# A change to a kernel

A Trainium2 kernel in Tile. Each change is traced through the code before it is run; then its result is given, and at the end why.

## The inputs

From the reference program:

~~~python
D_MODEL = 2048
BATCH = 1
SEQ = 256
DEPTH = 2
N_HEADS_MLA = 16
QK_NOPE_DIM = 128
QK_ROPE_DIM = 64
V_HEAD_DIM = 128
Q_LORA_RANK = 512
KV_LORA_RANK = 512
ROPE_THETA = 10000.0
Q_BLOCK = 128
LRU_WIDTH = D_MODEL
LRU_HEADS = 16
LRU_BLOCK = LRU_WIDTH // LRU_HEADS
CONV_WIDTH = 4
LRU_C = 8.0
D_FF = 4 * D_MODEL
PLE_DIM = 256
EPS = 1e-6
IN_SPLITS = (Q_LORA_RANK, KV_LORA_RANK + QK_ROPE_DIM, LRU_WIDTH, LRU_WIDTH, D_MODEL, D_MODEL)
D_IN = Q_LORA_RANK + KV_LORA_RANK + QK_ROPE_DIM + 2 * LRU_WIDTH + 2 * D_MODEL
kernel_name = 'hybrid_mla_rglru_gated_parallel'
_drawn_inputs = setup_inputs
def setup_inputs(seed: int = 0) -> dict:
    key = jax.random.key(seed)
    ks = jax.random.split(key, 26)
    f32 = jnp.float32
    def nrm(k, shape, fan_in):
        return jax.random.normal(k, shape, f32) * (fan_in ** -0.5)
    def gain(k, shape):
        return 1.0 + 0.02 * jax.random.normal(k, shape, f32)
    u = jax.random.uniform(ks[13], (DEPTH, LRU_WIDTH), f32, minval=0.9, maxval=0.999)
    a0 = u ** (1.0 / LRU_C)
    lru_lambda = jnp.log(a0) - jnp.log1p(-a0)
    return {
        'x': jax.random.normal(ks[0], (BATCH, SEQ, D_MODEL), f32),
        'p': jax.random.normal(ks[1], (DEPTH, BATCH, SEQ, PLE_DIM), f32),
        'positions': jnp.broadcast_to(jnp.arange(SEQ, dtype=jnp.int32)[None, :], (BATCH, SEQ)),
        'g_mix': gain(ks[2], (DEPTH, D_MODEL)),
        'w_in': nrm(ks[3], (DEPTH, D_MODEL, D_IN), D_MODEL),
        'g_q': gain(ks[4], (DEPTH, Q_LORA_RANK)),
        'w_qb': nrm(ks[5], (DEPTH, Q_LORA_RANK, N_HEADS_MLA * (QK_NOPE_DIM + QK_ROPE_DIM)), Q_LORA_RANK),
        'g_kv': gain(ks[6], (DEPTH, KV_LORA_RANK)),
        'w_kvb': nrm(ks[7], (DEPTH, KV_LORA_RANK, N_HEADS_MLA * (QK_NOPE_DIM + V_HEAD_DIM)), KV_LORA_RANK),
        'conv_w': nrm(ks[8], (DEPTH, CONV_WIDTH, LRU_WIDTH), CONV_WIDTH),
        'conv_b': 0.01 * jax.random.normal(ks[9], (DEPTH, LRU_WIDTH), f32),
        'w_a': nrm(ks[10], (DEPTH, LRU_HEADS, LRU_BLOCK, LRU_BLOCK), LRU_BLOCK),
        'b_a': 0.01 * jax.random.normal(ks[11], (DEPTH, LRU_WIDTH), f32),
        'w_x': nrm(ks[12], (DEPTH, LRU_HEADS, LRU_BLOCK, LRU_BLOCK), LRU_BLOCK),
        'b_x': 0.01 * jax.random.normal(ks[14], (DEPTH, LRU_WIDTH), f32),
        'lru_lambda': lru_lambda,
        'w_out': nrm(ks[15], (DEPTH, D_MODEL, D_MODEL), D_MODEL),
        'g_mlp': gain(ks[16], (DEPTH, D_MODEL)),
        'w_up': nrm(ks[17], (DEPTH, D_MODEL, D_FF), D_MODEL),
        'w_down': nrm(ks[18], (DEPTH, D_FF, D_MODEL), D_FF),
        'g_ple': gain(ks[19], (DEPTH, D_MODEL)),
        'w_ple_gate': nrm(ks[20], (DEPTH, D_MODEL, D_MODEL), D_MODEL),
        'w_ple_proj': nrm(ks[21], (DEPTH, PLE_DIM, D_MODEL), PLE_DIM),
        'g_final': gain(ks[22], (D_MODEL,)),
    }
def setup_inputs(seed=0):
    import zlib
    import numpy as np
    out = dict(_drawn_inputs(seed))
    spreads = {}
    factors = {'g_mix': 5.135,
     'g_q': 8.0,
     'g_kv': 8.0,
     'conv_b': 3.309,
     'b_a': 8.0,
     'b_x': 8.0,
     'g_ple': 8.0,
     'g_final': 2.817}
    for name, (base, spread) in spreads.items():
        noise = np.random.default_rng([zlib.crc32(name.encode()), seed]).standard_normal(out[name].shape)
        drawn = base * np.exp(spread * noise) if base else spread * noise
        out[name] = __import__('jax').numpy.asarray(drawn.astype(out[name].dtype))
    for name, factor in factors.items():
        out[name] = (out[name] * factor).astype(out[name].dtype)
    return out
~~~

## The kernel

This version passes the check below. Parts that the changes do not touch are left out, as marked.

~~~python
import math
from collections import deque
from contextlib import ExitStack, nullcontext
from fractions import Fraction
import concourse.bass as bass
import concourse.tile as tile
from concourse import mybir
from concourse._compat import with_exitstack
from concourse.masks import make_causal_mask, make_identity
F32 = mybir.dt.float32
F32R = mybir.dt.float32r
I32 = mybir.dt.int32
AF = mybir.ActivationFunctionType
ALU = mybir.AluOpType
PSUM = bass.MemoryType.PSUM
P = 128
S = 256
D = 2048
KT = D // P
DEPTH = 2
HEADS = 16
GROUPS = HEADS // 2
D_FF = 8192
CHUNKS = D_FF // D
EPS = 1e-6
ROPE_HALF = 32
THETA = 10000.0
SCALE = 192.0 ** -0.5
NEG = -1.0e30
GELU_C = math.sqrt(2.0 / math.pi)
ROUND = 12582912.0
PC = {}
# ... lines 33 to 39 left out
NPC = _c
HALVES_PER_LAYER = 2 * (4 + 4 + 1 + GROUPS * 10 + 16 + CHUNKS * 32 + 18)
_PI = Fraction(
# ... lines 43 to 58 left out
def _centered(x):
    x = x - math.floor(x)
    return x - 1 if x > Fraction(1, 2) else x
@with_exitstack
def trunk_kernel(ctx: ExitStack, tc: tile.TileContext, xT, pT, pos, par, gfin, invf, wu, out, cfg):
    nc = tc.nc
    const = ctx.enter_context(tc.tile_pool(name="const", bufs=1))
    wraw = ctx.enter_context(tc.tile_pool(name="wraw", bufs=cfg.get("raw", 6)))
    wsp = ctx.enter_context(tc.tile_pool(name="wsp", bufs=cfg.get("sp", 3)))
    tmp = ctx.enter_context(tc.tile_pool(name="tmp", bufs=cfg.get("tmp", 6)))
    att = ctx.enter_context(tc.tile_pool(name="att", bufs=1))
    tiny = ctx.enter_context(tc.tile_pool(name="tiny", bufs=4))
    banks = {
        t: (ctx.enter_context(tc.tile_pool(name=f"ps_{t}", bufs=n, space=PSUM)), n)
        for t, n in (("mm", 3), ("s", 2), ("t", 1), ("o", 1), ("r", 1))
    }
    V, A, T, G = nc.vector, nc.scalar, nc.tensor, nc.gpsimd
    def f(ap):
        return ap.bitcast(F32)
# ... lines 78 to 80 left out
    LA, PD = cfg.get("la", 2), cfg.get("pd", 8)
    def load(h):
        t = wraw.tile([P, 1024], F32, tag="raw", name=f"raw{h}")
        nc.sync.dma_start(out=t, in_=wu[h])
        raws[h] = t
    def load_to(h):
        while nxt["dma"] <= min(h, n_halves - 1):
            load(nxt["dma"])
            nxt["dma"] += 1
    E = {"P": 0.0, "V": 0.0, "A": 0.0, "G": 0.0}
    LATENCY = 0.12
    def split_half(h):
        load_to(h)
        src = raws.pop(h)
        hi = wsp.tile([P, 1024], F32R, tag="hi", name=f"hi{h}")
        lo = wsp.tile([P, 1024], F32R, tag="lo", name=f"lo{h}")
        A.activation(hi, src, AF.Copy)
        E["A"] = max(E["A"], E["P"]) + 0.95
        work(E["A"] + LATENCY - 0.3, E["A"])
        V.tensor_tensor(out=lo, in0=src, in1=f(hi), op=ALU.subtract)
        E["V"] = max(E["V"], E["A"] + LATENCY) + 1.14
        halves[h] = (hi, lo, E["V"] + LATENCY)
    jobs, done = [], {}
    WINDOW = cfg.get("window", 2600) / 1000.0
    STALL = cfg.get("stall", 1000) / 1000.0
    class Job:
        def __init__(self, keys, rank, deps, steps):
            self.keys, self.rank, self.deps, self.steps = keys, rank, deps, deque(steps)
            self.ready = E["P"]
        def start(self):
            if self.deps:
                if any(d not in done for d in self.deps):
                    return None
                self.ready = max([self.ready] + [done[d] for d in self.deps])
                self.deps = ()
            eng = self.steps[0][0]
            return max(E[eng], self.ready + LATENCY)
        def step(self, start):
            eng, cost, fn = self.steps.popleft()
            fn()
            E[eng] = self.ready = start + cost
            if not self.steps:
                jobs.remove(self)
                for k in self.keys:
                    done[k] = self.ready
        def force(self):
            for d in self.deps:
                for j in jobs:
                    if d in j.keys:
                        j.force()
                        break
            while self.steps:
                self.step(self.start())
    def later(key, *steps, deps=(), rank=1, also=()):
        job = Job((key, *also), rank, deps, steps)
        at = len(jobs)
        while at and jobs[at - 1].rank > rank:
            at -= 1
        jobs.insert(at, job)
    def need(key):
        if key not in done:
            next(j for j in jobs if key in j.keys).force()
        E["P"] = max(E["P"], done[key] + LATENCY)
    def work(until_v, until_a):
        until = {"V": until_v, "A": until_a, "G": until_v}
        while True:
            best = None
            for j in jobs:
                at = j.start()
                if at is None:
                    continue
                eng = j.steps[0][0]
                idle = at - E[eng]
                if at < until[eng] and (idle < 0.02 or at < E["P"] + STALL) and (best is None or idle < best[0] - 0.02):
                    best = (idle, at, j)
                    if idle < 0.02:
                        break
            if best is None:
                return
            best[2].step(best[1])
    def half():
        h = nxt["used"]
        nxt["used"] += 1
        while nxt["half"] <= min(h + min(LA, max(h - 1, 0)), n_halves - 1):
            split_half(nxt["half"])
            nxt["half"] += 1
        load_to(h + PD)
        work(E["P"] + WINDOW + 0.9, E["P"] + WINDOW)
        hi, lo, at = halves.pop(h)
        E["P"] = max(E["P"], at)
        return hi, lo
    def mm3(o, wh, wl, ah, al, start, stop):
        T.matmul(o, lhsT=wh, rhs=ah, start=start, stop=False)
        T.matmul(o, lhsT=wh, rhs=al, start=False, stop=False)
        T.matmul(o, lhsT=wl, rhs=ah, start=False, stop=stop)
        E["P"] += 0.328
    def mm_half(ps, act, s):
        hi, lo = half()
        for kk in range(8):
            k = 8 * s + kk
            need((act[1], k))
            c = slice(kk * P, (kk + 1) * P)
            both = act[0][:, k].rearrange("p a s -> p (a s)")
            if k == 15:
                T.matmul(ps[:, 0:S], lhsT=lo[:, c], rhs=act[0][:, k, 0, :], start=False, stop=False)
            T.matmul(ps, lhsT=hi[:, c], rhs=both, start=k == 0, stop=k == 15)
            if k < 15:
                T.matmul(ps[:, 0:S], lhsT=lo[:, c], rhs=act[0][:, k, 0, :], start=False, stop=False)
            E["P"] += 0.325
    readers = {}
    def bank(tag, name, key):
        pool, bufs = banks[tag]
        last = readers.setdefault(tag, [])
        if len(last) >= bufs:
            need(last[-bufs])
        last.append(key)
        return pool.tile([P, 512], F32, tag=tag, name=name)
    def mm_bank(name, key):
        return bank("mm", name, key)
    def mm_tile(name, key, act):
        ps = mm_bank(name, key)
        for i in range(2):
            mm_half(ps, act, i)
        return ps
    def mm_tiles(name, act, hooks=(), crossed=False):
        ps = []
        for i in range(4):
            t, s = (i % 2, i // 2) if crossed else (i // 2, i % 2)
            if s == 0:
                ps.append(mm_bank(f"{name}_{t}", (name, t)))
            mm_half(ps[t], act, s)
            if s == 1:
                yield t, ps[t]
            if i < len(hooks) and hooks[i] is not None:
                hooks[i]()
    def plus(o, ps):
        d = {}
        def copy():
            d["o"] = o()
            A.activation(d["o"], ps[:, S:512], AF.Copy)
        def add():
            V.tensor_tensor(out=d["o"], in0=ps[:, 0:S], in1=d["o"], op=ALU.add)
        return ("A", 0.27, copy), ("V", 0.36, add)
    def mm_pair(name, act, to, hooks=(), crossed=False):
        d = {}
        def part(t):
            if t == 0:
                d["t"] = to()
            return d["t"][:, t * S:(t + 1) * S]
        for t, ps in mm_tiles(name, act, hooks, crossed):
            later((name, t), *plus(lambda t=t: part(t), ps), deps=((name, 0),) if t else (), rank=-1)
        return d, ((name, 0), (name, 1))
    def dup(r, n=2):
        return r.unsqueeze(1).to_broadcast([P, n, S])
    def wide(t):
        return t.rearrange("p (a s) -> p a s", s=S)
    def t512(name):
        return tmp.tile([P, 512], F32, tag="t", name=name)
    def t256(name):
        return tmp.tile([P, S], F32, tag="h", bufs=cfg.get("tmp2", 3), name=name)
    x = const.tile([P, KT, S], F32, name="x")
    bufA, bufB = (const.tile([P, KT, 2, S], F32R, name=n) for n in ("bufA", "bufB"))
    parT = const.tile([P, DEPTH * NPC], F32, name="parT")
    gf = const.tile([P, KT], F32, name="gf")
    nc.sync.dma_start(out=parT, in_=par)
    nc.sync.dma_start(out=x[:, 0:2, :], in_=xT[:, 0:2, :])
    load_to(0)
    for c in (slice(2, 4), slice(4, 8), slice(8, 12), slice(12, 16)):
        nc.sync.dma_start(out=x[:, c, :], in_=xT[:, c, :])
        if c.start == 4:
            load_to(1)
    nc.sync.dma_start(out=gf, in_=gfin)
    def param(l, n, i=0, w=1):
        c, _ = PC[n]
        c += l * NPC + i
        return parT[:, c:c + w]
    ident = const.tile([P, P], F32, name="ident")
    make_identity(nc, ident)
    ones = const.tile([P, P], F32, name="ones")
    V.memset(ones, 1.0)
    power = const.tile([P, 4], F32, name="power")
    G.memset(power, -0.5)
    mask = const.tile([P, S], F32, name="mask")
    V.memset(mask[:, 0:P], 0.0)
    make_causal_mask(nc, mask[:, P:S], NEG)
    perm = const.tile([P, P], F32, name="perm")
    G.memset(perm, 0.0)
    for j in range(4):
        o = -32 if j % 2 == 0 else 32
        G.affine_select(
            out=perm[:, 32 * j:32 * j + 32], in_=perm[:, 32 * j:32 * j + 32],
            compare_op=ALU.not_equal, fill=-1.0 if j % 2 == 0 else 1.0,
            base=-32 * j + o, pattern=[[-1, 32]], channel_multiplier=1,
        )
    ropeC = const.tile([P, S], F32, name="ropeC")
    ropeS = const.tile([P, S], F32, name="ropeS")
    def rope_tables():
        fr = const.tile([P, 1], F32, name="invf")
        nc.sync.dma_start(out=fr, in_=invf)
        slots = []
        for n, tag in enumerate(("xch", "xcl", "vh", "vl")):
            w = att.tile([P, 512], F32, tag=tag, name=f"rope_w{n}")
            slots += [w[:, 0:S], w[:, S:512]]
# ... lines 284 to 286 left out
        def ts(*a, **kw):
            ops.append(("V", 0.21, lambda: V.tensor_scalar(*a, **kw)))
        def tt(*a, **kw):
            ops.append(("V", 0.35, lambda: V.tensor_tensor(*a, **kw)))
        def rounded(o, src, by):
            ts(out=o, in0=src, scalar1=by, scalar2=ROUND, op0=ALU.mult, op1=ALU.add)
            ts(out=o, in0=o, scalar1=ROUND, scalar2=None, op0=ALU.subtract)
        def less(o, src, kk, c):
            ops.append(("V", 0.35, lambda: V.scalar_tensor_tensor(out=o, in0=kk, scalar=-c, in1=src, op0=ALU.mult, op1=ALU.add)))
        ops.append(("V", 0.21, lambda: V.tensor_copy(ang, posi.bitcast(I32))))
        ts(out=ang, in0=ang, scalar1=fr, scalar2=None, op0=ALU.mult)
        rounded(p2, ang, 2.0 ** -20)
# ... lines 299 to 324 left out
        ts(out=k2, in0=k2, scalar1=-1.0, scalar2=math.pi / 2, op0=ALU.mult, op1=ALU.add)
        ops.append(("A", 1.0, lambda: A.activation(ropeS, k, AF.Sin)))
        ops.append(("A", 1.0, lambda: A.activation(ropeC, k2, AF.Sin)))
        later("rope", *ops, rank=1)
    cl = const.tile([P, DEPTH, 16], F32, name="cl")
    cl2 = const.tile([P, DEPTH, 16], F32, name="cl2")
    hba = const.tile([P, DEPTH, 16], F32, name="hba")
    hbx = const.tile([P, DEPTH, 16], F32, name="hbx")
    def lru_constants():
        work_ = t512("lru_c")
        used = [0]
        def t():
            used[0] += 2 * 16
            return work_[:, used[0] - 32:used[0]].rearrange("p (l n) -> p l n", l=DEPTH)
        def both(n):
            c = PC[n][0]
            return parT.rearrange("p (l n) -> p l n", l=DEPTH)[:, :, c:c + 16]
        lam = both("lam")
        neg, mx, ab, w, d, s, s2, acc = (t() for _ in range(8))
        ops = []
        def ts(out, in0, a, b=None, op0=ALU.mult, op1=ALU.add):
            kw = {} if b is None else {"op1": op1}
            ops.append(("V", 0.09, lambda: V.tensor_scalar(out=out, in0=in0, scalar1=a, scalar2=b, op0=op0, **kw)))
        def tt(out, in0, in1, op=ALU.mult):
            ops.append(("V", 0.1, lambda: V.tensor_tensor(out=out, in0=in0, in1=in1, op=op)))
        ts(hba, both("b_a"), 0.5)
        ts(hbx, both("b_x"), 0.5)
        ts(neg, lam, -1.0)
        ts(mx, neg, 0.0, op0=ALU.max)
        tt(ab, lam, neg, ALU.max)
        ops.append(("A", 0.2, lambda: A.activation(w, ab, AF.Exp, scale=-1.0)))
        ts(d, w, 2.0, op0=ALU.add)
        ops.append(("V", 0.3, lambda: V.reciprocal(ab, d)))
        tt(s, w, ab)
        tt(s2, s, s)
        ts(acc, s2, 1.0 / 17, 1.0 / 15)
        for n in (13, 11, 9, 7, 5, 3, 1):
            tt(acc, acc, s2)
            ts(acc, acc, 1.0 / n, op0=ALU.add)
        tt(acc, acc, s)
        ops.append(("V", 0.1, lambda: V.scalar_tensor_tensor(out=s2, in0=acc, scalar=2.0, in1=mx, op0=ALU.mult, op1=ALU.add)))
        ts(cl, s2, -4.0)
        ts(cl2, s2, -2.0)
        later("lru_c", *ops)
    class Norm:
        def __init__(self, name, n, parts=1, before=None):
            self.name, self.n, self.parts, self.before = name, n, parts, before
            self.acc, self.adds, self.extra = [None] * parts, [[] for _ in range(parts)], []
            self.tiles = {}
        def squares(self, key, src, i=0, deps=(), rank=1, last=False):
            self.adds[i].append(key)
            d = {}
            def square():
                if self.acc[i] is None:
                    d["sq"] = self.acc[i] = const.tile([P, 512], F32, tag="nacc", bufs=2, name=f"nacc_{self.name}_{i}")
                    d["first"] = True
                else:
                    d["sq"] = t512(f"sq_{self.name}")
                A.activation(d["sq"], src(), AF.Square)
            def add():
                if "first" not in d:
                    V.tensor_tensor(out=self.acc[i], in0=self.acc[i], in1=d["sq"], op=ALU.add)
            def fold():
                a = self.acc[i]
                V.tensor_tensor(out=a[:, 0:S], in0=a[:, 0:S], in1=a[:, S:512], op=ALU.add)
            later(key, ("A", 0.52, square), ("V", 0.6, add), deps=deps, rank=0 if last else rank)
            if last:
                later((self.name, "fold", i), ("V", 0.35, fold), deps=tuple(self.adds[i]), rank=0)
        def tile_squares(self, key, src, deps=(), rank=1):
            self.extra.append(key)
            def square():
                self.tiles[key] = t256(f"sq_{self.name}_{len(self.tiles)}")
                A.activation(self.tiles[key], src(), AF.Square)
            later(key, ("A", 0.3, square), deps=deps, rank=rank)
        def root(self, spread=True, where="r"):
            for i in range(self.parts):
                need((self.name, "fold", i))
            ms = bank(where, f"ms_{self.name}", (self.name, "y"))
            w = 2 * self.parts
            for i in range(self.parts):
                for j in range(2):
                    for n, key in enumerate([None] + self.extra):
                        if n:
                            need(key)
                        src = self.tiles[key] if n else self.acc[i]
                        T.matmul(
                            ms[:, 2 * i + j:2 * i + j + 1], lhsT=src[:, j * P:(j + 1) * P], rhs=ones[:, 0:1],
                            start=n == 0, stop=n == len(self.extra),
                        )
            E["P"] += 0.3 * w
            work = tiny.tile([P, 16], F32, tag="nt", bufs=2, name=f"nt_{self.name}")
            used = [0]
            def t():
                used[0] += w
                return work[:, used[0] - w:used[0]]
            v, y = t(), t()
            ops, src = [], ms[:, 0:w]
            def by_parts(o):
                return o.rearrange("p (n j) -> p n j", j=2)
            if self.before is not None:
                need((self.before.name, "y"))
                b, b2 = self.before.y, t()
                bb, bb2 = (o[:, 0:2].unsqueeze(1).to_broadcast([P, self.parts, 2]) for o in (b, b2))
                ops.append(("V", 0.07, lambda: V.tensor_tensor(out=b2[:, 0:2], in0=b, in1=b, op=ALU.mult)))
                ops.append(("V", 0.07, lambda: V.tensor_tensor(out=by_parts(v), in0=by_parts(ms[:, 0:w]), in1=bb2, op=ALU.mult)))
                src = v
            ops += [
                ("V", 0.07, lambda: V.tensor_scalar(out=v, in0=src, scalar1=1.0 / self.n, scalar2=EPS, op0=ALU.mult, op1=ALU.add)),
                ("G", 0.3 + 0.15 * w, lambda: G.tensor_tensor(out=y, in0=v, in1=power[:, 0:w], op=ALU.pow)),
            ]
            if self.before is not None:
                ops.append(("V", 0.07, lambda: V.tensor_tensor(out=by_parts(y), in0=by_parts(y), in1=bb, op=ALU.mult)))
            self.y = y
            def diagonals():
                self.dg = t512(f"dg_{self.name}")
                for i in range(w):
                    V.tensor_scalar(
                        out=self.dg[:, i * P:(i + 1) * P], in0=ident, scalar1=self.y[:, i:i + 1], scalar2=None, op0=ALU.mult,
                    )
            later((self.name, "y"), *ops, rank=-1)
            if spread:
                later((self.name, "dg"), ("V", 0.15 * w, diagonals), deps=((self.name, "y"),), rank=-1)
        def spread(self):
            need((self.name, "dg"))
            rb = bank("o", f"rb_{self.name}", (self.name, "R"))
            w = 2 * self.parts * P
            T.matmul(rb[:, 0:w], lhsT=ones, rhs=self.dg[:, 0:w], start=True, stop=True)
            E["P"] += 0.9 if w > S else 0.45
            def copy():
                if self.parts == 1:
                    self.R = const.tile([P, S], F32, tag="R", name=f"R_{self.name}")
                else:
                    self.R = t512(f"R_{self.name}")
                A.activation(self.R, rb[:, 0:w], AF.Copy)
            later((self.name, "R"), ("A", 0.3, copy), rank=0)
        def factor(self):
            return ((self.name, "R"),)
    def pair_of(buf, p):
        return buf[:, 2 * p:2 * p + 2, :].rearrange("p a s -> p (a s)")
    def parts(buf, p):
        return tuple(buf[:, 2 * p:2 * p + 2, w, :] for w in range(2))
    def x_split(pair, dst, l, gname, deps=(), rank=1):
        ts = [(param(l, gname, t), x[:, t, :], dst[0][:, t, 0, :], dst[0][:, t, 1, :]) for t in (2 * pair, 2 * pair + 1)]
        def high(t):
            g, src, h, lo = ts[t]
            A.activation(h, src, AF.Copy, scale=g)
        def low(t):
            g, src, h, lo = ts[t]
            V.scalar_tensor_tensor(out=lo, in0=src, scalar=g, in1=f(h), op0=ALU.mult, op1=ALU.subtract)
        for t in range(2):
            later((dst[1], 2 * pair + t), ("A", 0.4, lambda t=t: high(t)), ("V", 0.4, lambda t=t: low(t)), deps=deps[t:t + 1] if len(deps) > 1 else deps, rank=rank)
    PT = tuple(att.tile([P, 512], F32R, name=f"pt_{w}") for w in ("hi", "lo"))
    for w in PT:
        V.memset(f(w[:, 0:P]), 0.0)
    xbuf = att.tile([P, 2, 260], F32, name="xbuf")
    V.memset(xbuf[:, :, 0:4], 0.0)
    def split_steps(d, name, src, tag, cols=512):
        def high():
            d["src"] = src()
            for w in "hl":
                d[w] = att.tile([P, cols], F32R, name=f"{name}{w}", tag=f"{tag}{w}")
            A.activation(d["h"], d["src"], AF.Copy)
        def low():
            V.tensor_tensor(out=d["l"], in0=d["src"], in1=f(d["h"]), op=ALU.subtract)
        return ("A", 0.5 if cols > S else 0.3, high), ("V", 0.6 if cols > S else 0.35, low)
    def rotated(name, y, tag, where="r"):
        sw = bank(where, f"sw_{name}", ("rot", name))
        T.matmul(sw[:, 0:S], lhsT=perm, rhs=y, start=True, stop=True)
        d = {}
        def turn():
            t1, t2 = t256(f"t1_{name}"), t256(f"t2_{name}")
            V.tensor_tensor(out=t1, in0=y, in1=ropeC, op=ALU.mult)
            V.tensor_tensor(out=t2, in0=sw[:, 0:S], in1=ropeS, op=ALU.mult)
            V.tensor_tensor(out=t1, in0=t1, in1=t2, op=ALU.add)
            d["t"] = t1
        later(("rot", name), ("V", 1.1, turn), *split_steps(d, f"{tag}{name}", lambda: d["t"], tag, S), rank=0)
        return d
    BOUNDARY = {0: lambda n: (None, None, None, n.root), 1: lambda n: (None, None, n.spread)}
    def mixer(l, u, mg, norm):
        nl = Norm(f"c{l}", 512, 2, norm)
        raw, cn, late = {}, {}, []
        def dest(i, pr):
            raw[i, pr] = att.tile([P, 512], F32, tag="qk"[i] + "hl"[pr], name=f"raw{i}{pr}_{l}")
            return raw[i, pr]
# ... lines 509 to 518 left out
        def evac_kr():
            kr["y"] = att.tile([P, S], F32, tag="oT", name=f"ykr_{l}")
            return kr["y"]
# ... lines 522 to 526 left out
        def normed():
            def steps(i, pr):
                d = {}
                def scale():
                    if i not in cn:
                        cn[i] = tuple(att.tile([P, 4, S], F32R, name=f"c{i}{w}_{l}", tag=f"c{i}{w}") for w in ("hi", "lo"))
                    d["v"] = raw[i, pr]
                    for t in range(2):
                        V.scalar_tensor_tensor(
                            out=d["v"][:, t * S:(t + 1) * S], in0=d["v"][:, t * S:(t + 1) * S],
                            scalar=param(l, ("g_q", "g_kv")[i], 2 * pr + t), in1=nl.R[:, i * S:(i + 1) * S],
                            op0=ALU.mult, op1=ALU.mult,
                        )
                def high():
                    A.activation(pair_of(cn[i][0], pr), d["v"], AF.Copy)
                def low():
                    V.tensor_tensor(out=pair_of(cn[i][1], pr), in0=d["v"], in1=f(pair_of(cn[i][0], pr)), op=ALU.subtract)
                return ("V", 0.8, scale), ("A", 0.52, high), ("V", 0.6, low)
# ... lines 545 to 547 left out
        def rot_kr():
            need("rope")
            need(("kr", l))
            kr["rot"] = rotated(f"k{l}", kr["y"], "kr", "o")
        def spread():
            nl.spread()
            normed()
# ... lines 555 to 557 left out
    def group(l, g, u, mg, norm, cn, kr, first, rot_kr):
        nm = f"{l}_{g}"
# ... lines 560 to 562 left out
        def xb():
            V.tensor_tensor(out=xbuf[:, :, 4:260], in0=wide(d_x["t"]), in1=dup(norm.R), op=ALU.mult)
        def conv_first():
            t_["xc"] = att.tile([P, 512], F32, tag="xc", name=f"xc_{nm}")
            for t in range(2):
                A.activation(
                    t_["xc"][:, t * S:(t + 1) * S], xbuf[:, t, 4:260], AF.Identity,
                    bias=param(l, "conv_b", h0 + t), scale=param(l, "conv_w", 48 + h0 + t),
                )
        def conv(j):
            for t in range(2):
                c = t_["xc"][:, t * S:(t + 1) * S]
                V.scalar_tensor_tensor(
                    out=c, in0=xbuf[:, t, j + 1:j + 257], scalar=param(l, "conv_w", 16 * j + h0 + t), in1=c, op0=ALU.mult, op1=ALU.add,
                )
# ... lines 578 to 585 left out
        def y_evac():
            t_["y"] = att.tile([P, 512], F32, tag="gel", name=f"y_{nm}")
            V.tensor_tensor(out=wide(t_["y"]), in0=wide(d_y["t"]), in1=dup(norm.R), op=ALU.mult)
        def y_square():
            t_["y2"] = t512(f"y2_{nm}")
            A.activation(t_["y2"], t_["y"], AF.Square)
        def y_cube():
            y2 = t_["y2"]
            V.tensor_scalar(out=y2, in0=y2, scalar1=0.044715, scalar2=1.0, op0=ALU.mult, op1=ALU.add)
            V.tensor_tensor(out=y2, in0=y2, in1=t_["y"], op=ALU.mult)
        def y_tanh():
            A.activation(t_["y2"], t_["y2"], AF.Tanh, scale=GELU_C)
        def y_gelu():
            V.scalar_tensor_tensor(out=t_["y"], in0=t_["y2"], scalar=1.0, in1=t_["y"], op0=ALU.add, op1=ALU.mult)
# ... lines 600 to 603 left out
        )
        def gate_steps(d, name, c=slice(0, 512)):
            n = (c.stop - c.start) // S
            def evac():
                t_[name] = d["t"]
                V.tensor_tensor(out=wide(t_[name][:, c]), in0=wide(t_[name][:, c]), in1=dup(norm.R, n), op=ALU.mult)
            def tanh():
                A.activation(t_[name][:, c], t_[name][:, c], AF.Tanh, scale=0.5)
            return (("V", 0.6, evac), ("A", 0.52, tanh)) if n > 1 else (("V", 0.35, evac), ("A", 0.3, tanh))
        def rec_gated():
            V.scalar_tensor_tensor(out=t_["hh"], in0=t_["gr"], scalar=1.0, in1=t_["hh"], op0=ALU.add, op1=ALU.mult)
        def rec_gate(hooks=()):
            d_gr, k_gr = mm_pair(f"gr_{nm}", u, lambda: t512(f"gr_{nm}"), hooks)
            later(("gr", nm), *gate_steps(d_gr, "gr"), deps=norm.factor() + k_gr, rank=0)
            later(("recg", nm), ("V", 0.6, rec_gated), deps=(("gr", nm), ("rec", nm)))
        if g == 0:
            rec_gate()
        def rows(o, w, act, i):
            for k in range(4):
                need(("cn", l, i, k // 2))
                mm3(o, w[0][:, act(k)], w[1][:, act(k)], cn[i][0][:, k, :], cn[i][1][:, k, :], k == 0, k == 3)
# ... lines 625 to 630 left out
        hi, lo = half()
# ... lines 632 to 654 left out
        def q_rope():
            t_["yq"] = t256(f"yq_{nm}")
            A.activation(t_["yq"], ps_p[:, 0:S], AF.Copy)
# ... lines 658 to 665 left out
            def gates(t, ps_l, sl):
                if t == 0:
                    for n in ("tha", "thx", "ee"):
                        t_[n] = t512(f"{n}_{nm}")
                A.activation(t_["tha"][:, sl], ps_l[:, 0:S], AF.Tanh, bias=hba[:, l, h0 + t:h0 + t + 1], scale=0.5)
                A.activation(t_["thx"][:, sl], ps_l[:, S:512], AF.Tanh, bias=hbx[:, l, h0 + t:h0 + t + 1], scale=0.5)
            def decay(t, sl):
                c, c2 = cl[:, l, h0 + t:h0 + t + 1], cl2[:, l, h0 + t:h0 + t + 1]
                A.activation(t_["ee"][:, sl], t_["tha"][:, sl], AF.Exp, bias=c, scale=c)
                A.activation(t_["tha"][:, sl], t_["tha"][:, sl], AF.Tanh, bias=c2, scale=c2)
# ... lines 676 to 680 left out
        def rec_a():
            am1 = t_["ee"]
            t_["zz"] = t512(f"zz_{nm}")
            V.scalar_tensor_tensor(out=am1, in0=t_["ee"], scalar=1.0, in1=t_["tha"], op0=ALU.add, op1=ALU.mult)
            V.scalar_tensor_tensor(out=t_["zz"], in0=am1, scalar=2.0, in1=am1, op0=ALU.add, op1=ALU.mult)
        def rec_s():
            A.activation(t_["zz"], t_["zz"], AF.Sqrt, scale=-0.25)
        def rec_b():
            V.tensor_scalar(out=t_["ee"], in0=t_["ee"], scalar1=1.0, scalar2=None, op0=ALU.add)
            V.memset(wide(t_["ee"])[:, :, 0:1], 0.0)
            V.scalar_tensor_tensor(out=t_["thx"], in0=t_["thx"], scalar=1.0, in1=t_["xc"], op0=ALU.add, op1=ALU.mult)
        def rec_c():
            V.tensor_tensor(out=t_["thx"], in0=t_["thx"], in1=t_["zz"], op=ALU.mult)
            hh = t_["hh"] = att.tile([P, 512], F32, tag="rec", name=f"hh_{nm}")
            V.tensor_tensor_scan(out=hh, data0=t_["ee"], data1=t_["thx"], initial=0.0, op0=ALU.mult, op1=ALU.add)
        def rec_d():
            V.tensor_tensor(out=t_["hh"], in0=t_["hh"], in1=t_["y"], op=ALU.mult)
# ... lines 698 to 701 left out
        def rot_q():
            need(("qr", nm))
            t_["qr"] = rotated(f"q{nm}", t_["yq"], "qr")
        def scores(t):
# ... lines 706 to 719 left out
            def mask_max():
                w["sm"] = t512(f"sm{t}_{nm}")
                w["st"] = tiny.tile([P, 8], F32, tag="st", name=f"st{t}_{nm}")
                for n, c in enumerate(cols):
                    V.tensor_tensor_reduce(
                        out=w["sm"][:, c], in0=s[:, c], in1=mask[:, n * P:S], scale=1.0, scalar=-3.0e38,
                        op0=ALU.add, op1=ALU.max, accum_out=w["st"][:, n:n + 1],
                    )
                V.tensor_scalar(out=w["st"][:, 2:4], in0=w["st"][:, 0:2], scalar1=-SCALE, scalar2=None, op0=ALU.mult)
            def expo():
                e = t_["p", t] = att.tile([P, 384], F32, tag=f"p{t}", name=f"p{t}_{nm}")
                for n, c in enumerate(cols):
                    A.activation(e[:, c], w["sm"][:, c], AF.Exp, bias=w["st"][:, 2 + n:3 + n], scale=SCALE, accum_out=w["st"][:, 4 + n:5 + n])
            def scale():
                V.reciprocal(w["st"][:, 6:8], w["st"][:, 4:6])
                e = t_["p", t]
                for n, c in enumerate(cols):
                    V.tensor_scalar(out=e[:, c], in0=e[:, c], scalar1=w["st"][:, 6 + n:7 + n], scalar2=None, op0=ALU.mult)
            later(("p", t, nm), ("V", 0.75, mask_max), ("A", 0.65, expo), ("V", 0.5, scale), rank=-1)
        def turned(t):
            need(("p", t, nm))
            e = t_["p", t]
            pt = bank("t", f"pt{t}_{nm}", ("pt", t, nm))
            T.transpose(pt[:, 256:384], e[:, 256:384], ident)
            T.transpose(pt[:, 384:512], e[:, 0:128], ident)
            T.transpose(pt[:, 128:256], e[:, 128:256], ident)
            def high():
                A.activation(PT[0][:, P:512], pt[:, P:512], AF.Copy)
            def low():
                V.tensor_tensor(out=PT[1][:, P:512], in0=pt[:, P:512], in1=f(PT[0][:, P:512]), op=ALU.subtract)
            later(("pt", t, nm), ("A", 0.4, high), ("V", 0.5, low), rank=-2)
        def values(t):
# ... lines 752 to 758 left out
            def evac():
                if t == 0:
                    t_["oT"] = att.tile([P, 512], F32, tag="oT", name=f"oT_{nm}")
                A.activation(t_["oT"][:, t * S:(t + 1) * S], o[:, 0:S], AF.Copy)
            later(("o", t, nm), ("A", 0.27, evac), rank=-1)
        def values0():
            values(0)
            turned(1)
# ... lines 767 to 770 left out
        def merge_steps(t0, n):
            c = slice(t0 * S, (t0 + n) * S)
            cv, ca = (0.6, 0.52) if n > 1 else (0.35, 0.3)
            h, lo = (mg[0][:, h0 + t0:h0 + t0 + n, w, :] for w in range(2))
            def gated():
                V.scalar_tensor_tensor(out=t_["ga"][:, c], in0=t_["ga"][:, c], scalar=1.0, in1=t_["oT"][:, c], op0=ALU.add, op1=ALU.mult)
            def merged():
                V.scalar_tensor_tensor(out=t_["ga"][:, c], in0=t_["hh"][:, c], scalar=0.5, in1=t_["ga"][:, c], op0=ALU.mult, op1=ALU.add)
            def high():
                A.activation(h, wide(t_["ga"][:, c]), AF.Copy, scale=0.5)
            def low():
                V.scalar_tensor_tensor(out=lo, in0=wide(t_["ga"][:, c]), scalar=0.5, in1=f(h), op0=ALU.mult, op1=ALU.subtract)
            return ("V", cv, gated), ("V", cv, merged), ("A", ca, high), ("V", cv, low)
        deps = (("recg", nm), ("o", 0, nm), ("o", 1, nm))
        if g < GROUPS - 1:
            later(("ga", nm), *gate_steps(d_ga, "ga"), deps=norm.factor() + k_ga, rank=0)
            later((mg[1], h0), *merge_steps(0, 2), deps=deps + (("ga", nm),), also=((mg[1], h0 + 1),))
        else:
            for t in range(2):
                later(("ga", nm, t), *gate_steps(d_ga, "ga", slice(t * S, (t + 1) * S)), deps=norm.factor() + k_ga[t:t + 1], rank=-1)
                later((mg[1], h0 + t), *merge_steps(t, 1), deps=deps + (("ga", nm, t),), rank=-1)
        return () if g else late
    def residual(name, act, after):
        def add(ps, t):
            V.tensor_tensor(out=x[:, t, :], in0=ps[:, 0:S], in1=x[:, t, :], op=ALU.add)
            V.tensor_tensor(out=x[:, t, :], in0=ps[:, S:512], in1=x[:, t, :], op=ALU.add)
        for pr in range(8):
            keys = tuple((f"{name}_{pr}", t) for t in range(2))
            for t, ps in mm_tiles(f"{name}_{pr}", act, (), pr == 0):
                later(keys[t], ("V", 0.8, lambda ps=ps, t=2 * pr + t: add(ps, t)), rank=-1)
            if after is not None:
                after(pr, keys)
    def mlp(l, a, hid, norm, after):
        for c in range(CHUNKS):
            h_ = (hid, f"hid{l}_{c}")
            for pr in range(8):
                nm = f"{l}_{c}_{pr}"
                if c == CHUNKS - 1 and pr in (1, 5):
                    (ple_fetch, ple_rows)[pr // 5](l)
                d_u, k_u = mm_pair(f"up{nm}", a, lambda nm=nm: t512(f"upr{nm}"), BOUNDARY.get(8 * c + pr, lambda n: ())(norm), pr == 0)
                def steps(d, pr, nm):
                    h, lo = parts(hid, pr)
                    def evac():
                        V.scalar_tensor_tensor(out=wide(d["t"]), in0=wide(d["t"]), scalar=0.0, in1=dup(norm.R), op0=ALU.max, op1=ALU.mult)
                    def square():
                        d["sq"] = t512(f"ups{nm}")
                        A.activation(h, wide(d["t"]), AF.Square)
                        A.activation(d["sq"], d["t"], AF.Square)
                    def low():
                        V.tensor_tensor(out=lo, in0=wide(d["sq"]), in1=f(h), op=ALU.subtract)
                    return evac, square, low
                evac, square, low = steps(d_u, pr, nm)
                later(("up", nm), ("V", 0.6, evac), deps=norm.factor() + k_u, rank=0)
                later((h_[1], 2 * pr), ("A", 1.04, square), ("V", 0.6, low), deps=(("up", nm),), also=((h_[1], 2 * pr + 1),))
            residual(f"down{l}_{c}", h_, after if c == CHUNKS - 1 else None)
    pe_in = {}
    def ple_fetch(l):
        pe_in["raw"] = att.tile([P, 512], F32, tag="oT", name=f"praw{l}")
        nc.sync.dma_start(out=wide(pe_in["raw"]), in_=pT[l])
    def ple_rows(l):
        later(("pe", l), *split_steps(pe_in, f"pe{l}", lambda: pe_in["raw"], "k"), rank=2)
    def ple(l, a, norm, after, hooks, by_tile=None):
        need(("pe", l))
        ph, pl = (pe_in[w].rearrange("p (a s) -> p a s", s=S) for w in "hl")
        for pr in range(8):
            nm = f"{l}_{pr}"
            if pr % 2 == 0:
                hi, lo = half()
                pps = []
                for e in range(2):
                    pp = bank("s" if pr % 4 == 0 else "to"[e], f"pp{nm}_{e}", ("pg", f"{l}_{pr + e}"))
                    for t in range(2):
                        for k in range(2):
                            c = slice((4 * k + 2 * e + t) * P, (4 * k + 2 * e + t + 1) * P)
                            mm3(pp[:, t * S:(t + 1) * S], hi[:, c], lo[:, c], ph[:, k, :], pl[:, k, :], k == 0, k == 1)
                    pps.append(pp)
            def steps(d, pp, xs):
                def scale():
                    V.tensor_tensor(out=wide(d["t"]), in0=wide(d["t"]), in1=dup(norm.R, d["t"].shape[1] // S), op=ALU.mult)
                def tanh():
                    A.activation(d["t"], d["t"], AF.Tanh, scale=0.5)
                def mul():
                    V.scalar_tensor_tensor(out=d["t"], in0=d["t"], scalar=1.0, in1=pp, op0=ALU.add, op1=ALU.mult)
                def add():
                    V.scalar_tensor_tensor(out=xs, in0=d["t"], scalar=0.5, in1=xs, op0=ALU.mult, op1=ALU.add)
                return scale, tanh, mul, add
            if pr == 7:
                keys = tuple(("pg", nm, t) for t in range(2))
                for t in range(2):
                    ps = mm_tile(f"pg{nm}_{t}", ("pg1", nm, t), a)
                    d = {}
                    def part(d, t):
                        d["t"] = t256(f"pgt{nm}_{t}")
                        return d["t"]
                    scale, tanh, mul, add = steps(d, pps[1][:, t * S:(t + 1) * S], x[:, 14 + t, :])
                    later(("pg1", nm, t), *plus(lambda d=d, t=t: part(d, t), ps), rank=-3)
                    later(
                        keys[t], ("V", 0.35, scale), ("A", 0.3, tanh), ("V", 0.35, mul), ("V", 0.35, add),
                        deps=(("pg1", nm, t),), rank=-3, also=(("pg", nm),) if t else (),
                    )
                    if by_tile is not None:
                        by_tile(t, keys[t])
                if by_tile is None:
                    after(pr, keys)
            else:
                hook = BOUNDARY[pr](norm) if pr < 2 else hooks(pr)
                d, keys = mm_pair(f"pg{nm}", a, lambda nm=nm: t512(f"pgt{nm}"), hook, pr == 0)
                scale, tanh, mul, add = steps(d, pps[pr % 2], pair_of(x, pr))
                later(
                    ("pg", nm), ("V", 0.6, scale), ("A", 0.52, tanh), ("V", 0.6, mul), ("V", 0.6, add),
                    deps=norm.factor() + keys,
                )
                after(pr, (("pg", nm),))
    def main():
        def follow(dst, l, gname, norm):
            def after(pr, keys):
                x_split(pr, dst, l, gname, deps=keys, rank=0 if pr == 7 else 1)
                norm.squares((norm.name, "sq", pr), lambda: pair_of(x, pr), deps=keys, last=pr == 7)
            return after
        n_mix = Norm("mix0", D)
        u = (bufA, "u_mix0")
        for pr in range(8):
            x_split(pr, u, 0, "g_mix", rank=0)
        for pr in range(8):
            n_mix.squares(("mix0", "sq", pr), lambda pr=pr: pair_of(x, pr), last=pr == 7)
        for t in range(2):
            next(j for j in jobs if (u[1], t) in j.keys).force()
        for l in range(DEPTH):
            a, b = (bufA, bufB) if l % 2 == 0 else (bufB, bufA)
            last = l == DEPTH - 1
            mg = (b, f"mg{l}")
            mixer(l, u, mg, n_mix)
            n_mlp, n_ple, n_mix = Norm(f"mlp{l}", D), Norm(f"ple{l}", D), Norm(f"mix{l + 1}", D)
            u = (a, f"u_mlp{l}")
            residual(f"out{l}", mg, follow(u, l, "g_mlp", n_mlp))
            v = (a, f"u_ple{l}")
            mlp(l, u, b, n_mlp, follow(v, l, "g_ple", n_ple))
            u = (b, f"u_mix{l + 1}")
            if last:
                ple(l, v, n_ple, finish, lambda pr: (None, None, None, lambda: [turn_rows(p) for p in range(pr - 1 if pr > 2 else 0, pr)]), last_tile)
            else:
                ple(l, v, n_ple, follow(u, l + 1, "g_mix", n_mix), lambda pr: ())
        final()
    rows_ = {}
    fin = Norm("fin", D)
    def finish(pr, keys):
        fin.squares(("fin", "sq", pr), lambda: pair_of(x, pr), deps=keys, last=pr == 6)
        def gained():
            xg = rows_["xg", pr] = t512(f"xg{pr}")
            for t in range(2):
                A.activation(xg[:, t * S:(t + 1) * S], x[:, 2 * pr + t, :], AF.Copy, scale=gf[:, 2 * pr + t:2 * pr + t + 1])
        later(("xg", pr), ("A", 0.8, gained), deps=keys)
    def last_tile(t, key):
        fin.tile_squares(("fin", "tile", t), lambda: x[:, 14 + t, :], deps=(key,), rank=-3)
        if t == 0:
            rows_["xg", 7] = t512("xg7")
        def gained():
            A.activation(rows_["xg", 7][:, t * S:(t + 1) * S], x[:, 14 + t, :], AF.Copy, scale=gf[:, 14 + t:15 + t])
        later(("xg", 7, t), ("A", 0.4, gained), deps=(key,), rank=-2)
        if t == 0:
            turn_rows(6)
    def turn(pt, at, xg, t):
        for j in range(2):
            T.transpose(pt[:, at + j * P:at + (j + 1) * P], xg[:, t * S + j * P:t * S + (j + 1) * P], ident)
    def rows_tile(j, hf, q):
        if (j, hf) not in rows_:
            rows_[j, hf] = att.tile([P, 1024], F32, tag=("c0hi", "c0lo", "c1hi", "c1lo")[2 * hf + j], name=f"rows{j}{hf}")
        return rows_[j, hf][:, q * S:(q + 1) * S]
    def turn_rows(pr):
        need(("xg", pr))
        pt = bank("r", f"xt{pr}", ("rows", pr))
        for t in range(2):
            turn(pt, t * S, rows_["xg", pr], t)
        def copy():
            hf, q = divmod(pr, 4)
            for j in range(2):
                A.activation(
                    rows_tile(j, hf, q).rearrange("p (t c) -> p t c", t=2),
                    pt.rearrange("p (t j c) -> p j t c", t=2, j=2)[:, j], AF.Copy,
                )
        later(("rows", pr), ("A", 0.6, copy))
    def final():
        for t in range(2):
            need(("xg", 7, t))
            pt = bank("ro"[t], f"xt7{t}", ("rows", 7, t))
            turn(pt, 0, rows_["xg", 7], t)
            def copy(pt, t):
                for j in range(2):
                    o, i = rows_tile(j, 1, 3)[:, t * P:(t + 1) * P], pt[:, j * P:(j + 1) * P]
                    A.activation(o, i, AF.Copy)
            later(("rows", 7, t), ("A", 0.4, lambda pt=pt, t=t: copy(pt, t)), rank=-1)
            if t == 0:
                fin.root(False, "t")
        need((fin.name, "y"))
        for t in range(2):
            need(("rows", 7, t))
        for hf in range(2):
            for j in range(2):
                r, g = rows_[j, hf], fin.y[:, j:j + 1]
                if j == 0:
                    V.tensor_scalar(out=r, in0=r, scalar1=g, scalar2=None, op0=ALU.mult)
                else:
                    A.activation(r, r, AF.Copy, scale=g)
                nc.sync.dma_start(out=out[j, :, hf * 1024:(hf + 1) * 1024], in_=r)
    with tc.manual_schedule() if cfg.get("manual", True) else nullcontext():
        main()
def _features(v):
    import numpy as np
    return np.ascontiguousarray(v.reshape(-1, P).T)
def _blocks(w):
    k, c = w.shape
    return w.reshape(k // P, P, c // P, P).transpose(2, 1, 0, 3).reshape(c // P, P, k)
def _rows(w):
    k, c = w.shape
    return w.reshape(k // P, P, c).transpose(1, 0, 2).reshape(P, -1)
def _weight_halves(a):
    import numpy as np
    out = np.empty((DEPTH * HALVES_PER_LAYER, P, 1024), np.float32)
    n = [0]
    def put(w):
        out[n[0]] = w
        n[0] += 1
    def blocks(w, crossed=False):
        order = [(t, s) for t in range(len(w)) for s in range(2)]
        if crossed:
            order[0:4] = [(t, s) for s in range(2) for t in range(2)]
        for t, s in order:
            put(w[t][:, 1024 * s:1024 * (s + 1)])
    for l in range(DEPTH):
# ... lines 1000 to 1008 left out
        for g in range(GROUPS):
            h = slice(2 * g, 2 * g + 2)
            blocks(xb[h])
            blocks(yb[h])
# ... lines 1013 to 1033 left out
CFG = {}
def kernel(**inputs):
# ... lines 1036 to 1046 left out
    )
    half = np.arange(ROPE_HALF, dtype=np.float64)
    invf = (THETA ** (-half * (2.0 / (2 * ROPE_HALF)))).astype(np.float32)
    arrays = {
        "xT": np.ascontiguousarray(a["x"].reshape(S, KT, P).transpose(2, 1, 0)),
# ... lines 1052 to 1055 left out
        "invf": np.tile(invf, 4).reshape(P, 1),
# ... lines 1057 to 1059 left out
    args = [
        nc.dram_tensor(n, v.shape, mybir.dt.from_np(v.dtype), kind="ExternalInput").ap()
        for n, v in arrays.items()
    ]
    o = nc.dram_tensor("y", (2, P, D), F32, kind="ExternalOutput").ap()
# ... lines 1065 to 1069 left out
~~~

## The check

Each version is built for the chip and then run in the instruction-level simulator with its race detector on. The run must end, and the outputs must be finite and agree with the reference within bounds. A version can fail by a data race, a semaphore race, a deadlock, NaN or inf, wrong values, a read of memory that it has not written, or a refusal by the build. The simulator fills memory that was never written with NaN and refuses most reads of bytes that still belong to an earlier tile. Tile gives a tile its slot at its first write; tiles of one tag take their slots in the order in which the code first writes them, while other ready work may be reordered; a deadlock over slots is found when the kernel is built. The race detector takes semaphore waits and drains, with what follows from them, as order. Queue order serves between TensorE's matmuls and transposes, except in the row-tile case below; on another engine it does not order a compute instruction's write after an earlier compute instruction's read, whatever the distance. It also counts as data races, when nothing orders them, two engines on one PSUM bank and 32-partition quadrant, reads included; two matmuls from different row tiles of one tiling mode into one bank and quadrant; and two Pool instructions in which different Q7 cores both read or both write the same 16 partitions, the cores being counted from each operand's start partition. A wait on an engine's compute instruction covers its earlier compute instructions. Most reads of SBUF or PSUM bytes last written under another tensor's name are refused, padding included.

## Change 1, to the kernel above

~~~diff
--- before.py
+++ after.py
@@ -202,6 +202,14 @@
         for i in range(2):
             mm_half(ps, act, i)
         return ps
+    def mm_single(ps, act):
+        for s in range(2):
+            hi, lo = half()
+            for kk in range(8):
+                k = 8 * s + kk
+                need((act[1], k))
+                c = slice(kk * P, (kk + 1) * P)
+                mm3(ps[:, 0:S], hi[:, c], lo[:, c], act[0][:, k, 0, :], act[0][:, k, 1, :], k == 0, k == 15)
     def mm_tiles(name, act, hooks=(), crossed=False):
         ps = []
         for i in range(4):
@@ -259,7 +267,7 @@
     ones = const.tile([P, P], F32, name="ones")
     V.memset(ones, 1.0)
     power = const.tile([P, 4], F32, name="power")
-    G.memset(power, -0.5)
+    A.activation(power, ones[:, 0:4], AF.Copy, scale=-0.5)
     mask = const.tile([P, S], F32, name="mask")
     V.memset(mask[:, 0:P], 0.0)
     make_causal_mask(nc, mask[:, P:S], NEG)
@@ -390,15 +398,24 @@
             later(key, ("A", 0.52, square), ("V", 0.6, add), deps=deps, rank=0 if last else rank)
             if last:
                 later((self.name, "fold", i), ("V", 0.35, fold), deps=tuple(self.adds[i]), rank=0)
-        def tile_squares(self, key, src, deps=(), rank=1):
-            self.extra.append(key)
+        def tile_squares(self, key, src, deps=(), rank=1, last=False):
+            if last:
+                self.extra.append(key)
+            def add():
+                V.tensor_tensor(out=self.acc[0][:, 0:S], in0=self.acc[0][:, 0:S], in1=self.tiles[key], op=ALU.add)
             def square():
                 self.tiles[key] = t256(f"sq_{self.name}_{len(self.tiles)}")
                 A.activation(self.tiles[key], src(), AF.Square)
-            later(key, ("A", 0.3, square), deps=deps, rank=rank)
+            if last:
+                later(key, ("A", 0.3, square), deps=deps, rank=rank)
+            else:
+                later(key, ("A", 0.3, square), ("V", 0.35, add), deps=deps + ((self.name, "fold", 0),), rank=rank)
+                self.adds[0].append(key)
         def root(self, spread=True, where="r"):
             for i in range(self.parts):
                 need((self.name, "fold", i))
+                for key in self.adds[i]:
+                    need(key)
             ms = bank(where, f"ms_{self.name}", (self.name, "y"))
             w = 2 * self.parts
             for i in range(self.parts):
@@ -857,17 +874,27 @@
             if pr == 7:
                 keys = tuple(("pg", nm, t) for t in range(2))
                 for t in range(2):
-                    ps = mm_tile(f"pg{nm}_{t}", ("pg1", nm, t), a)
+                    single = by_tile is not None and t == 1
+                    ps = mm_bank(f"pg{nm}_{t}", ("pg1", nm, t))
+                    if single:
+                        mm_single(ps, a)
+                    else:
+                        for i in range(2):
+                            mm_half(ps, a, i)
                     d = {}
                     def part(d, t):
                         d["t"] = t256(f"pgt{nm}_{t}")
                         return d["t"]
+                    def scaled(d, ps, t):
+                        V.tensor_tensor(out=part(d, t), in0=ps[:, 0:S], in1=norm.R, op=ALU.mult)
                     scale, tanh, mul, add = steps(d, pps[1][:, t * S:(t + 1) * S], x[:, 14 + t, :])
-                    later(("pg1", nm, t), *plus(lambda d=d, t=t: part(d, t), ps), rank=-3)
-                    later(
-                        keys[t], ("V", 0.35, scale), ("A", 0.3, tanh), ("V", 0.35, mul), ("V", 0.35, add),
-                        deps=(("pg1", nm, t),), rank=-3, also=(("pg", nm),) if t else (),
-                    )
+                    rest = ("A", 0.3, tanh), ("V", 0.35, mul), ("V", 0.35, add)
+                    if single:
+                        later(("pg1", nm, t), ("V", 0.35, lambda d=d, ps=ps, t=t: scaled(d, ps, t)), rank=-3)
+                    else:
+                        later(("pg1", nm, t), *plus(lambda d=d, t=t: part(d, t), ps), rank=-3)
+                        rest = (("V", 0.35, scale), *rest)
+                    later(keys[t], *rest, deps=(("pg1", nm, t),), rank=-3, also=(("pg", nm),) if t else ())
                     if by_tile is not None:
                         by_tile(t, keys[t])
                 if by_tile is None:
@@ -921,14 +948,12 @@
                 A.activation(xg[:, t * S:(t + 1) * S], x[:, 2 * pr + t, :], AF.Copy, scale=gf[:, 2 * pr + t:2 * pr + t + 1])
         later(("xg", pr), ("A", 0.8, gained), deps=keys)
     def last_tile(t, key):
-        fin.tile_squares(("fin", "tile", t), lambda: x[:, 14 + t, :], deps=(key,), rank=-3)
+        fin.tile_squares(("fin", "tile", t), lambda: x[:, 14 + t, :], deps=(key,), rank=-3, last=t == 1)
         if t == 0:
             rows_["xg", 7] = t512("xg7")
         def gained():
             A.activation(rows_["xg", 7][:, t * S:(t + 1) * S], x[:, 14 + t, :], AF.Copy, scale=gf[:, 14 + t:15 + t])
         later(("xg", 7, t), ("A", 0.4, gained), deps=(key,), rank=-2)
-        if t == 0:
-            turn_rows(6)
     def turn(pt, at, xg, t):
         for j in range(2):
             T.transpose(pt[:, at + j * P:at + (j + 1) * P], xg[:, t * S + j * P:t * S + (j + 1) * P], ident)
@@ -950,9 +975,10 @@
                 )
         later(("rows", pr), ("A", 0.6, copy))
     def final():
+        turn_rows(6)
         for t in range(2):
             need(("xg", 7, t))
-            pt = bank("ro"[t], f"xt7{t}", ("rows", 7, t))
+            pt = bank("s", f"xt7{t}", ("rows", 7, t))
             turn(pt, 0, rows_["xg", 7], t)
             def copy(pt, t):
                 for j in range(2):
~~~

### Trace

1. The hunks in diff order.
   - `mm_single`: new TensorE path on `ps[:, 0:S]`, using two halves and `act[0][:, k, 0/1, :]`.
   - `power`: now written by ScalarE from `ones[:, 0:4]`, no longer by `G.memset`.
   - `tile_squares`: gains `last`. A non-last tile is added into `acc[0][:, 0:S]` on VectorE after the fold, and its key goes into `adds[0]`.
   - `root`: also needs every key of `adds[i]`.
   - `ple`, pr 7: t = 1 of the last layer takes `mm_single` and `scaled`; tag "h" tiles, one "mm" bank.
   - `last_tile`: passes `last=t == 1` and loses `turn_rows(6)`.
   - `final`: starts with `turn_rows(6)`, and the two `xt7` banks move from "r" and "o" to "s".

2. `power`. `ones` is [P, 128] and `V.memset(ones, 1.0)` stands just above. Copy with scale -0.5 gives -0.5 in all four columns. The reader is `G.tensor_tensor(... in1=power[:, 0:w], op=ALU.pow)` with w = 2 or 4. ScalarE may read and write SBUF, and Tile generates the cross-engine semaphores for both edges. Closed.

3. `mm_single`. Does it consume the same weights? The old `mm_tile` called `mm_half` twice, one `half()` each; the new loop calls `half()` for s = 0 and 1. The count per layer stays equal.
   - First trip, k = 0: `mm3` issues hi·ah with start, then hi·al, then lo·ah without start.
   - Middle, k = 8: s = 1, kk = 0, no start and no stop.
   - Last, k = 15: lo·ah has stop.
   - All three products fall into columns 0:256 of one bank, so no add of the two halves is needed. Only one start is issued in the bank for this group, so no bits are cleared midway.

   `need((act[1], k))` precedes each read of `act`. Closed.

4. `scaled`. Is the normalisation still applied once? For the single tile, `rest` is tanh, mul, add; `scaled` multiplies `ps[:, 0:S]` by `norm.R` into `part(d, t)`, which sets `d["t"]` before tanh reads it. One PSUM operand and one SBUF operand, VectorE, legal. For t = 0, `plus` is followed by `scale`, as before. `norm.R` already served pairs 0 to 6. The key `("pg1", nm, 1)` is still produced by a job, so the later bank reader list resolves.

5. `tile_squares`. Could the fold wait on the tile while the tile waits on the fold? The fold job takes `deps=tuple(self.adds[i])` at pr = 6, when `adds[0]` holds the keys of pr 0 to 6. The tile key is appended afterwards, at pr = 7, so no cycle exists. Tile 0 then adds 256 columns into `acc[0][:, 0:S]` after the fold. `root` needs the fold, then `("fin", "tile", 0)`, then reads `acc[0]` with start and `tiles[("fin","tile",1)]` with stop. `extra` holds one key, so n runs over 0 and 1 and `stop=n == 1` is right. For other norms the added needs name jobs that the fold has already forced. Closed.

6. Tag "h", three slots: `pgt` 0, `sq_fin_0`, `pgt` 1, `sq_fin_1` come near the end. The fourth needs an earlier slot; `pgt` 0 is last read by the add of `keys[0]`, which depends on nothing later. `sq_fin_0` is now released by a VectorE add rather than by `root`. No slot cycle shows. On tag "t", `xg6` lives longer, until `final`, but pr 7 asks only for `xg7` of that tag, out of six slots.

7. Banks. `xt70` and `xt71` on "s": the reader list ends with `("pg","1_4")`, `("pg","1_5")` from pr = 4, so `need(last[-2])` meets jobs that exist. The `ms_fin` bank "t" waits on `("pg","1_6")`. In `ple`, bank "o" still carries the projection for pr 7 and is no longer reused by `xt71`. No bank is shared by live tiles.

8. What else went with the "r" bank? `bank` contains `need(last[-bufs])`, which forces the previous reader job. For "r" with one buffer this forced `("rows", pr - 1)` at each `turn_rows` after `turn_rows(0)`. Sequence on "r" now: `turn_rows(0)` and `turn_rows(1)` at pr 2, then 2, 3, 4, 5 at pr 3 to 6, and 6 in `final`. `turn_rows(6)` forces `("rows", 5)`. It then registers `later(("rows", 6), ("A", 0.6, copy))`, which only queues the copy. Formerly `xt70` on "r" forced `("rows", 6)`. Now nothing asks for "r" again.

9. Does anything else run job `("rows", 6)`? Candidates:
   - `work` is called only from `half` and `split_half`. All halves are consumed before `final`, since its first line follows the end of `ple`.
   - `need` calls in `final` after `turn_rows(6)`: `("xg", 7, t)`, the "s" keys `pg 1_4` and `pg 1_5`, those inside `root`, `("fin", "y")`, and `("rows", 7, t)`.
   - `force` walks only a job's own `deps`. `("rows", 7, t)` has none, and none of the other jobs lists `("rows", 6)`.
   - The end of `main` flushes no remaining jobs; `manual_schedule` wraps instructions already issued, while this copy is still an uncalled Python closure.

   So the ScalarE copies of pr = 6 are never emitted.

10. The bytes affected: `divmod(6, 4)` gives hf = 1, q = 2, thus columns 512:768 of `rows_[0, 1]` and `rows_[1, 1]`, tags "c1hi" and "c1lo". Other writers: pr 4 fills 0:256, pr 5 fills 256:512, and the two pr 7 copies fill 768:1024. Columns 512:768 get no write under the `rows` name. Those slots earlier held `cn[1]` tiles of the mixer, [P, 4, S], the same 4096 bytes per partition. The closing loop reads the whole tile: `V.tensor_scalar(out=r, in0=r, ...)` for j = 0 and `A.activation(r, r, ...)` for j = 1. Both take in bytes of the earlier tile, on every schedule.

11. Weighing: the arithmetic of `mm_single`, the folded square and the constant all close. The fault is the lost forcing of `("rows", 6)`, certain and independent of timing. It is met when the hf = 1 tiles are scaled, after hf = 0 has passed. The forecast is a refused read of bytes last written under another tensor's name.

Verdict before the run: it reads memory that it has not written, or goes out of bounds (chance of passing: 3 in 100).

### Result

The version read memory that it had not written, or went out of bounds.

~~~text
RuntimeError: Attempt to read data for sbuf tensor rows01_27843 (id: 3810) accessed memory that's potentially conflicting with
  - c1hi_1_14760 (line 549, id: 2027)
~~~

## Trying a fix

Steps 8 to 10 found it: `rows01_27843` is `rows_[0, 1]`, tag "c1hi", whose unwritten columns 512:768 still belong to `c1hi_1_14760`. The repair must force `("rows", 6)` before the closing loop; a `need` in `final` does so without restoring the old bank use.

~~~diff
--- before.py
+++ after.py
@@ -989,4 +989,5 @@
                 fin.root(False, "t")
         need((fin.name, "y"))
+        need(("rows", 6))
         for t in range(2):
             need(("rows", 7, t))
~~~

`need` issues both ScalarE copies of pair 6 before either hf = 1 tile is scaled; pairs 4 and 5 are already forced by the reuse of bank "r", and pair 7 by its own keys. The copies add no tile or bank, and their source in "r" has no later owner. The remaining risk is a fault in the folded square or the single matmul path that the refused read hid, which the walk of both makes unlikely. Chance of passing: 93 in 100.

The patched version passed the check.

The run confirms that the added `need` supplies the missing copy, and that nothing else in the change stops the check; the patched version was not run on a chip. The patch cures the fault and keeps every hunk of the change. A `need` right after `turn_rows(6)` would also serve. No hunk was tested alone, so none is proven by itself.

## Why change 1 failed

A queued job runs only when `need`, another job or `main` directly forces it or `work` picks it; this rule comes from the kernel's own code. Before the change, opening `xt70` on the one-buffer bank "r" forced `("rows", 6)` if `work` had not run it. The change took away both ways: `turn_rows(6)` now queues the job after the last `half`, so no `work` follows, and `xt70` no longer asks for "r". By the code a chip would be harmed too: stale `c1hi` bytes would be scaled into the output (not run).

The trace in hindsight. Steps 8 to 10 decided it, and their conclusion holds. Recounted: 4 × 256 × 4 and 1024 × 4 both give 4096 bytes, and the `turn_rows` order 0, 1 at pr 2, then 2 to 5 at pr 3 to 6, holds. The pass of the patched version bears out the outcome of steps 2 to 7 for the simulator, since it keeps the rest of the change. Step 5's claim about other norms rests partly on left-out lines of `mixer`.

To carry over. When a change moves or drops a bank request or a `need`, or queues a job later, in a kernel that emits work lazily, list the jobs that it forced or that `work` could still pick, and find who forces each of them now, above all the last job queued on a bank.
